# A change to a kernel

A Trainium2 kernel in raw Bass. Each change is traced through the code before it is run; then its result is given, and at the end why.

## The inputs

From the reference program:

~~~python
D_MODEL = 2048
BATCH = 1
SEQ = 256
DEPTH = 1
CHUNK = 64
D_MIX = D_MODEL
D_LRU = D_MIX // 2
N_LRU_HEADS = 8
LRU_HEAD_DIM = D_LRU // N_LRU_HEADS
D_SC = D_MIX - D_LRU
N_SC_GROUPS = 16
SC_GROUP_DIM = D_SC // N_SC_GROUPS
LRU_CONV_W = 4
SC_CONV_W = 3
RG_C = 8.0
D_FF = 5632
EPS = 1e-6
D_IN = 2 * D_LRU + 3 * D_SC
kernel_name = "hybrid_rglru_shortconv_macaron_block"
_drawn_inputs = setup_inputs
def setup_inputs(seed: int = 0) -> dict:
    key = jax.random.key(seed)
    ks = jax.random.split(key, 32)
    f32 = jnp.float32
    def nrm(k, shape, fan_in):
        return jax.random.normal(k, shape, f32) * (fan_in ** -0.5)
    def gain(k, shape):
        return 1.0 + 0.05 * jax.random.normal(k, shape, f32)
    L = DEPTH
    u = jax.random.uniform(ks[20], (L, D_LRU), f32, 0.9, 0.999)
    a0 = u ** (1.0 / RG_C)
    lam = jnp.log(a0) - jnp.log1p(-a0)
    return {
        "x": jax.random.normal(ks[0], (BATCH, SEQ, D_MODEL), f32),
        "ffn1_pre_g": gain(ks[1], (L, D_MODEL)),
        "ffn1_w_gate": nrm(ks[2], (L, D_MODEL, D_FF), D_MODEL),
        "ffn1_w_up": nrm(ks[3], (L, D_MODEL, D_FF), D_MODEL),
        "ffn1_w_down": nrm(ks[4], (L, D_FF, D_MODEL), D_FF),
        "ffn1_post_g": gain(ks[5], (L, D_MODEL)),
        "mix_pre_g": gain(ks[6], (L, D_MODEL)),
        "w_in": nrm(ks[7], (L, D_MODEL, D_IN), D_MODEL),
        "lru_conv_w": nrm(ks[8], (L, LRU_CONV_W, D_LRU), LRU_CONV_W),
        "lru_conv_b": 0.01 * jax.random.normal(ks[9], (L, D_LRU), f32),
        "lru_w_r": nrm(ks[10], (L, N_LRU_HEADS, LRU_HEAD_DIM, LRU_HEAD_DIM), LRU_HEAD_DIM),
        "lru_b_r": 0.01 * jax.random.normal(ks[11], (L, N_LRU_HEADS, LRU_HEAD_DIM), f32),
        "lru_w_i": nrm(ks[12], (L, N_LRU_HEADS, LRU_HEAD_DIM, LRU_HEAD_DIM), LRU_HEAD_DIM),
        "lru_b_i": 0.01 * jax.random.normal(ks[13], (L, N_LRU_HEADS, LRU_HEAD_DIM), f32),
        "lru_lambda": lam,
        "sc_conv_w": nrm(ks[14], (L, SC_CONV_W, D_SC), SC_CONV_W),
        "w_out": nrm(ks[15], (L, D_MIX, D_MODEL), D_MIX),
        "mix_post_g": gain(ks[16], (L, D_MODEL)),
        "ffn2_pre_g": gain(ks[17], (L, D_MODEL)),
        "ffn2_w_gate": nrm(ks[18], (L, D_MODEL, D_FF), D_MODEL),
        "ffn2_w_up": nrm(ks[19], (L, D_MODEL, D_FF), D_MODEL),
        "ffn2_w_down": nrm(ks[21], (L, D_FF, D_MODEL), D_FF),
        "ffn2_post_g": gain(ks[22], (L, D_MODEL)),
    }
def setup_inputs(seed=0):
    import zlib
    import numpy as np
    out = dict(_drawn_inputs(seed))
    spreads = {}
    factors = {'lru_conv_b': 3.309, 'lru_b_r': 64.0, 'lru_b_i': 52.549, 'ffn2_post_g': 3.577}
    for name, (base, spread) in spreads.items():
        noise = np.random.default_rng([zlib.crc32(name.encode()), seed]).standard_normal(out[name].shape)
        drawn = base * np.exp(spread * noise) if base else spread * noise
        out[name] = __import__('jax').numpy.asarray(drawn.astype(out[name].dtype))
    for name, factor in factors.items():
        out[name] = (out[name] * factor).astype(out[name].dtype)
    return out
~~~

## The kernel

This version passes the check below. Parts that the changes do not touch are left out, as marked.

~~~python
# ... lines 1 to 6 stand in the diff
GK = 2
SLOTS = 4
EPS = 1e-6
def hybrid_block_kernel(nc, x, f1_pre, f1_wg, f1_wu, f1_wd, f1_post, mix_pre, w_in, conv_w, conv_b,
                        w_r, b_r, w_i, b_i, lam, sc_w, w_out, mix_post, f2_pre, f2_wg, f2_wu, f2_wd,
                        f2_post, out):
    f32, f32r = mybir.dt.float32, mybir.dt.float32r
    ALU, ACT, AX = mybir.AluOpType, mybir.ActivationFunctionType, mybir.AxisListType
    ds = bass.ds
    D, F = f1_wg.shape[1], f1_wg.shape[2]
    DIN = w_in.shape[2]
    DL = lam.shape[1]
    HEADS = w_r.shape[1]
    TAPS_A, TAPS_B = conv_w.shape[1], sc_w.shape[1]
    T = TOK * P
    KD, KF = D // P, F // P
    MC = W // P
    NC = D // W
    FC = F // W
    JC = DL // W
    GP, GF = KD // GK, KF // GK
    assert x.shape == (1, T, D) and DIN == 5 * DL and 2 * DL == D and JC == 2 and HEADS == DL // P
    assert GP == 2 * SLOTS and GF == 22 and NC == 4
    four = [j % SLOTS for j in range(GP)]
    slots, starts = [], {}
    for name, n, pattern in (("up1", 2, four), ("down1", 1, four), ("in", 5 * JC, four),
                             ("out", NC, four), ("up2", 2, four), ("down2", 1, four)):
        starts[name] = len(slots)
        slots += pattern * n
    starts["end"] = len(slots)
    before, uses, last_use, count = [], [], [None] * SLOTS, [0] * SLOTS
    for g, s in enumerate(slots):
        before.append(last_use[s])
        count[s] += 1
        uses.append(count[s])
        last_use[s] = g
    class Place:
# ... lines 44 to 89 left out
    KK = list(range(GF)) + [GF - 2, GF - 1]
    for k in range(SLOTS, GF - 2, 2):
        KK += [k + 1, k]
    DS = tuple(g for g, k in enumerate(KK) if k % 2 == 0 and (SLOTS + 2 if g < GF else SLOTS) <= k < GF - 2)
    ND, NF_D = len(DS), (GF - 2 - SLOTS) // 2
    N1, N5, N6, N7, N2, N4, N3, N8 = range(8)
    S1, S2, S4, D1 = range(4)
    assert GF == 22 and NC == 4 and len(KK) == NU and NF_D == 8 and DS[-1] == NU - 1
    def lin(q, a, b):
        it, c = q
        return a * c + b if isinstance(it, int) else it * (TURN * a) + (a * c + b)
    def rows(w):
        return w[0].rearrange("(k p) n -> p k n", p=P)
    ffn_w = {0: (rows(f1_wg), rows(f1_wu), rows(f1_wd)), 1: (rows(f2_wg), rows(f2_wu), rows(f2_wd))}
    w_in_v, w_out_v = rows(w_in), rows(w_out)
    x_v, out_v = rows(x), rows(out)
    keep = nc.dram_tensor("resid_keep", [P, TOK, D], f32, kind="Internal").ap()
    ctx = ExitStack()
    with ctx:
        def sb(name, shape, dt=f32):
            return ctx.enter_context(nc.sbuf_tensor(name, shape, dt))
        def sem(name):
            return ctx.enter_context(nc.semaphore(name))
        ring_at = (nc.sbuf_base + 31) // 32 * 32
        raw = sb("raw", [P, SLOTS, GK, W])
        w_hi = sb("w_hi", [P, SLOTS, GK, W], f32r)
        w_lo = sb("w_lo", [P, SLOTS, GK, W], f32r)
        xT_hi = sb("xT_hi", [P, KD, T], f32r)
        xT_lo = sb("xT_lo", [P, KD, T], f32r)
        resid = sb("resid", [P, TOK, D])
        gpost = sb("gpost", [P, D])
        act_g = sb("act_g", [P, TOK, W])
        hid = sb("hid", [P, TOK, W])
        hid_x = sb("hid_x", [P, TOK, W])
        ident = sb("ident", [P, P])
        NB = 2 * KD + (TAPS_A + 4 + TAPS_B) * HEADS
# ... lines 126 to 132 stand in the diff
        power = sb("power", [P, TOK])
        soft = sb("soft", [P, 5, HEADS])
        sp4 = sb("sp4", [P, HEADS])
        sp8n = sb("sp8n", [P, HEADS])
        line = 512
        first = (nc.sbuf_base + 31) // 32 * 32
        region_at = first + (ring_at - first) % line
        region_size = 4 * 2 * KF * T
        sb("region", [P, (region_at - first + region_size) // 4])
        def at(name, shape, offset, dt=f32):
            size = 4
            for n in shape[1:]:
                size *= n
            assert offset + size <= region_size
            return nc.alloc_sbuf_tensor_at(name, shape, dt, offset=region_at + offset), offset + size
        hT_all, o = at("hT_all", [P, 2, KF, T], 0, f32r)
        hT_hi, hT_lo, o = hT_all[:, 0], hT_all[:, 1], o // 2
        hT32, _ = at("hT32", [P, KF, T], o)
        xf, o = at("xf", [P, n_forms, 2, P], 0, f32r)
        xf32, _ = at("xf32", [P, n_forms, 2, P], 0)
        x32, _ = at("x32", [P, KD, T], o)
        tsum, _ = at("tsum", [P, 2, 3, W], o)
        t_lo, o = at("t_lo", [P, 2, 3, W], o, f32r)
        act_x, o = at("act_x", [P, TOK, W], o)
        assert o <= 4 * KF * T
        def over(name, shape, dt, place):
            return nc.alloc_sbuf_tensor_at(name, shape, dt, offset=place)
        ring = 4 * SLOTS * GK * W
        resid_at = ring_at + 3 * ring + 2 * 4 * KD * T
        u_raw = [over(f"u_raw{n}", [P, 2, 4, W], f32, a) for n, a in enumerate((ring_at, resid_at))]
        u_lo = [over(f"u_lo{n}", [P, 2, 4, W], f32r, a) for n, a in enumerate((ring_at, resid_at))]
        u_hi = [over(f"u_hi{n}", [P, 2, 4, W], f32r, a) for n, a in enumerate((ring_at + 2 * ring, ring_at + ring))]
        t_hi = [over("t_hi0", [P, 3, W], f32r, resid_at + 4 * TOK * D),
                over("t_hi1", [P, 3, W], f32r, region_at + 4 * KF * T + 4 * (KF - 2 * MC) * T)]
        xT_at, gpost_at = ring_at + 3 * ring, resid_at + 4 * TOK * D
        xg = over("xg", [P, NF_D, 4, 2, P], f32r, xT_at)
# ... lines 169 to 199 left out
        xc, o = at("xc", [P, MC, T], o)
        rr, o = at("rr", [P, MC, T], o)
        ii, o = at("ii", [P, MC, T], o)
        gl0, o = at("gl0", [P, MC, T], o)
        gl1, o = at("gl1", [P, MC, T], o)
        xpad, o = at("xpad", [P, MC, pad + T], o)
        assert o <= 4 * KF * T
        o = 4 * KF * T + 4 * KD * T
        aa, o = at("aa", [P, MC, T], o)
        bb, o = at("bb", [P, MC, T], o)
        cc, o = at("cc", [P, MC, T], o)
        yc, o = at("yc", [P, MC, T], o)
        yy, o = at("yy", [P, MC, T], o)
        w_ri, o = at("w_ri", [P, 2, HEADS, P], o)
        gl = (gl0, gl1)
        ps = ctx.enter_context(nc.psum_tensor("ps", [P, 8 * W], f32))
        XP, HD = 4, 6
        def bank(n, width=W, start=0):
            if isinstance(n, int):
                return ps[:, n * W + start:n * W + start + width]
            return ps[:, ds(n * W + start, width)]
        def columns(n, width=W):
            return slice(n * width, n * width + width) if isinstance(n, int) else ds(n * width, width)
        def part(t):
            return slice(t * P, t * P + P)
        raw_full = [sem(f"raw_full{s}") for s in range(SLOTS)]
        hi_ready = sem("hi_ready")
        lo_ready = sem("lo_ready")
        w_used = sem("w_used")
        tok0_done = sem("tok0_done")
        x_in = [sem(f"x_in{k}") for k in range(TOK * NC)]
        table_in = sem("table_in")
        small_a_in, small_b_in = sem("small_a_in"), sem("small_b_in")
        heads_in, gpost_in = sem("heads_in"), sem("gpost_in")
        pool_set = sem("pool_set")
        pads_set = sem("pads_set")
        small_xp = sem("small_xp")
# ... lines 237 to 243 stand in the diff
        blk_hi = sem("blk_hi")
        blk_lo = sem("blk_lo")
        blk_sq = sem("blk_sq")
        tot_pre, mean_pre = sem("tot_pre"), sem("mean_pre")
        rstd_pre = sem("rstd_pre")
        silu_done = sem("silu_done")
        hid_done = sem("hid_done")
        hid_xp = sem("hid_xp")
        hT_hi_done = sem("hT_hi_done")
        hT_lo_done = sem("hT_lo_done")
        z_out = sem("z_out")
        z_xp = sem("z_xp")
        z_taken = sem("z_taken")
        step = sem("step")
        lam_neg = sem("lam_neg")
        lam_sig = sem("lam_sig")
        xc_ready = sem("xc_ready")
        head_mm = sem("head_mm")
        head_sig = sem("head_sig")
        tanh_done = sem("tanh_done")
        a_done = sem("a_done")
        sqrt_done = sem("sqrt_done")
        y_ready = sem("y_ready")
        y_hi = sem("y_hi")
        y_lo = sem("y_lo")
        stored = sem("stored")
        unit_raw = [sem(f"unit_raw{n}") for n in range(4)]
        pair_raw = {p: sem(f"pair_raw{p}") for p in SEVEN[1]}
        pair_sum = {p: sem(f"pair_sum{p}") for p in SEVEN[1]}
        pair_used = sem("pair_used")
        unit_hi, unit_lo = sem("unit_hi"), sem("unit_lo")
        unit_used = sem("unit_used")
        sums_done = sem("sums_done")
        t_hi_done, t_lo_done = sem("t_hi_done"), sem("t_lo_done")
        bank_done = sem("bank_done")
        m1_out = sem("m1_out")
# ... lines 280 to 343 left out
        BLOCKS = [(0, 0), (0, 1), (1, 0), (1, 1), (0, 2), (0, 3), (1, 2), (1, 3)]
        NBLK = len(BLOCKS)
# ... lines 346 to 371 left out
        def _(sync):
# ... lines 373 to 377 left out
            def load_gain(g, first=0, end=D):
                sync.dma_start(gpost[:, first:end], g[:, first:end].broadcast_to([P, end - first])).then_inc(gpost_in, 16)
# ... lines 380 to 390 left out
            def load_chunk(pl, w, c, js):
                for j in js:
                    load(pl, j, w[:, GK * j:GK * j + GK, columns(c)])
            def ffn(f):
                up, down = starts[f"up{f + 1}"], starts[f"down{f + 1}"]
                w_gate, w_up, w_down = ffn_w[f]
                for j in range(GP):
                    load_chunk(Place(up), w_gate, 0, [j])
                    for k in (X_LOADS[j] if f == 0 else ()):
                        t, c = BLOCKS[k]
                        sync.dma_start(resid[:, t, columns(c)], x_v[:, t, columns(c)]).then_inc(x_in[k], 16)
                if f == 0:
                    load_small_b()
                for j in range(GP):
                    load_chunk(Place(up + GP), w_up, 0, [j])
                    if f == 1 and j == 3:
                        sync.wait_ge(resid_new, 2 * NBLK)
# ... lines 408 to 432 left out
                for j in range(2 * SLOTS):
                    if j < SLOTS:
                        if j % 2 == 0:
                            sync.wait_ge(d_used, d_count(f, NU - 4 + j // 2))
                        sync.dma_start(raw[:, pl.slot(j)], w_down[:, GK * j:GK * j + GK, columns(2)]
                                       ).then_inc(raw_full[pl.slot(j)], 16)
                    else:
                        load(pl, j, w_down[:, GK * (j - SLOTS):GK * (j - SLOTS) + GK, columns(3)])
# ... lines 441 to 445 left out
            def load_half(f, w, q):
                it, c = q
                for p in ((2, 0, 1, 3, 4, 5, 6, 7) if c == 0 else range(GP)):
                    if c == 0 and p < 4:
# ... lines 450 to 452 left out
                        elif p == 2:
                            sync.wait_ge(blk_sq, NBLK * (2 * f + 1))
# ... lines 455 to 463 left out
                        if old[1] >= 0 and seven(old, r):
                            sync.wait_ge(pair_used, seven_count(f, old, r))
                        elif old[1] >= 0:
                            sync.wait_ge(unit_used, unit_count(f, old, r))
                        sync.dma_start(raw_u[:, B12], w[:, GK * p + 1, cols(1, 1)]).then_inc(pair_raw[p], 16)
                    if q[1] or p >= 4:
                        sync.wait_ge(unit_used, unit_count(f, q, p - 4))
                    if seven(q, p):
                        sync.dma_start(raw_u[:, B21:B22 + 1].rearrange("p n c -> p (n c)"),
                                       w[:, GK * p, cols(0, 2)]).then_inc(unit_raw[p % 4], 16)
                        sync.dma_start(raw_u[:, B11], w[:, GK * p + 1, cols(0, 1)]).then_inc(unit_raw[p % 4], 16)
                    else:
                        sync.dma_start(raw_u.rearrange("p (k n) c -> p k (n c)", k=GK),
                                       w[:, GK * p:GK * p + GK, cols(0, 2)]).then_inc(unit_raw[p % 4], 16)
            HEADS_LOAD = {(1, 4): (0, w_r), (2, 2): (1, w_i)}
            X_LOADS = ((0, 1), (2,), (3,), (4, 5, 6, 7), (), (), (), ())
            ffn(0)
            for q, (kind, jc) in enumerate(Z):
                for j in range(GP):
                    if (q, j) in HEADS_LOAD:
                        m, w = HEADS_LOAD[q, j]
                        sync.wait_ge(w_used, starts["in"])
                        sync.dma_start(w_ri[:, m], w[0].rearrange("h d e -> d h e")).then_inc(heads_in, 16)
                    elif (q, j) == (3, 0):
                        sync.wait_ge(fg_done, TOK * NC)
                        load_gain(mix_post)
                    load_chunk(Place(starts["in"] + GP * q), w_in_v, Z_COL[kind] // W + jc, [j])
            load_chunk(Place(starts["out"]), w_out_v, 0, range(GP))
            with sync.Fori(0, NC - 1) as it:
                load_chunk(Place(starts["out"] + GP, it, GP), w_out_v, it + 1, range(GP))
            ffn(1)
            for n in range(TOK * NC):
                t, c = n // NC, n % NC
                sync.wait_ge(resid_new, 2 * NBLK + n + 1)
                sync.dma_start(out_v[:, t, columns(c)], resid[:, t, columns(c)]).then_inc(stored, 16)
            sync.wait_ge(stored, 16 * TOK * NC)
# ... lines 500 to 513 stand in the diff
                for j in POOL_SPLITS[r]:
                    pool.wait_ge(hi_ready, pl.count(j))
                    pool.wait_ge(lo_ready, pl.count(j - 1))
                    s = pl.slot(j)
                    pool.tensor_tensor(w_lo[:, s], raw[:, s], w_hi[:, s].bitcast(f32), ALU.subtract
                                       ).then_inc(lo_ready, 1)
            def pre(r):
                pool.wait_ge(mean_pre, r + 1)
                pool.tensor_tensor(rstd[:, 1, :], mean[:, 1, :], power[:], ALU.pow).then_inc(rstd_pre, 1)
            def forms(f):
                for k, (t, c) in enumerate(BLOCKS):
                    pool.wait_ge(blk_lo, NBLK * 2 * f + k + 1)
                    tiles = slice(MC * c, MC * c + MC)
                    pool.tensor_tensor(x32[:, tiles, part(t)], xT_hi[:, tiles, part(t)].bitcast(f32),
                                       xT_lo[:, tiles, part(t)].bitcast(f32), ALU.add).then_inc(x32_done, 1)
                pool.wait_ge(x32_done, NBLK * (f + 1))
                def form(name, p):
                    return xf32[:, FORM[p, name]:FORM_END:6, 1]
                def tile(p, k, t):
                    return x32[:, 2 * p + k:KD:4, part(t)]
                base = NF * f
                pool.tensor_tensor(form("D1", 0), tile(0, 1, 0), tile(0, 1, 1), ALU.subtract).then_inc(form_sum, 1)
                pool.tensor_tensor(xf32[:, FORM[0, "D2"], 1], x32[:, 0, part(0)], x32[:, 0, part(1)], ALU.subtract
                                   ).then_inc(form_sum, 1)
                pool.tensor_tensor(form("D1", 1), tile(1, 1, 0), tile(1, 1, 1), ALU.subtract).then_inc(form_sum, 1)
                pool.tensor_tensor(form("D2", 1), tile(1, 0, 0), tile(1, 0, 1), ALU.subtract).then_inc(form_sum, 1)
                pool.tensor_tensor(form("S1", 0), tile(0, 1, 1), tile(0, 0, 1), ALU.add).then_inc(form_sum, 1)
                pool.wait_ge(form_sum, base + 5)
                pool.tensor_tensor(form("S2", 0), form("S1", 0), tile(0, 1, 0), ALU.subtract).then_inc(form_sum, 1)
                pool.wait_ge(form_sum, base + 6)
                pool.tensor_tensor(form("S4", 0), tile(0, 0, 0), form("S2", 0), ALU.subtract).then_inc(form_sum, 1)
                def one(name):
                    return xf32[:, FORM[3, name], 1]
                pool.tensor_tensor(one("S1"), x32[:, 7, part(1)], x32[:, 6, part(1)], ALU.add).then_inc(form_sum, 1)
                pool.wait_ge(form_sum, base + 8)
                pool.tensor_tensor(one("S2"), one("S1"), x32[:, 7, part(0)], ALU.subtract).then_inc(form_sum, 1)
                pool.wait_ge(form_sum, base + 9)
                pool.tensor_tensor(one("S4"), x32[:, 6, part(0)], one("S2"), ALU.subtract).then_inc(form_sum, 1)
            def pair_sums(f):
                for q in range(HALVES):
                    for p in SEVEN[q]:
                        first = W + 2 * W * (q // 2)
                        pool.wait_ge(pair_raw[p], pair_count(f, (0, q), p))
                        pool.dma_start(unit(u_raw, p)[:, B12], ffn_w[f][q % 2][:, GK * p + 1, first:first + W],
                                       accum_op=ALU.add).then_inc(pair_sum[p], 16)
            def down_pairs(f):
                for g in DS:
# ... lines 561 to 564 left out
                    pool.dma_start(d_raw[d_place(g)][:, B12], ffn_w[f][2][:, GK * KK[g] + 1, first:first + W],
                                   accum_op=ALU.add).then_inc(d_pair[n], 16)
# ... lines 567 to 575 left out
            post(1)
            splits(2)
            forms(1)
            pre(2)
            pair_sums(1)
            down_pairs(1)
            post(2)
        @block.scalar
        def _(act):
            sc = nc.scalar
            act.dma_start(small_a[:], f1_pre[0].rearrange("(k p) -> k p", p=P)).then_inc(small_a_in, 16)
            act.wait_ge(pool_set, 1)
            sc.activation(act_g[:, 0, 0:1], power[:, 0:1], ACT.Copy).then_inc(table_in, 1)
            act.wait_ge(table_in, 1)
            def split(pl, j):
                s = pl.slot(j)
                act.wait_ge(raw_full[s], pl.loaded(j))
                if not pl.first(j):
                    act.wait_ge(w_used, pl.freed(j))
                sc.copy(w_hi[:, s], raw[:, s]).then_inc(hi_ready, 1)
            def bank_square(n, t, out=act_g):
                sc.activation(out[:, t], bank(n * 2 + t), ACT.Square,
                              accum_out=sums[:, 0, t, (slice(n, n + 1) if isinstance(n, int) else ds(n, 1))]
                              ).then_inc(sq_done, 1)
            def last_square(d, t):
                if d != 1:
                    act.wait_ge(rest_added, TOK * NC * (d // 2) + 3 * TOK + t + 1)
                elif t == 0:
                    act.wait_ge(tok0_done, 1 + NC)
                else:
                    act.wait_ge(w_used, starts["up2"])
                bank_square(NC - 1, t)
            def block_hi(r, k):
                t, c = BLOCKS[k]
                act.wait_ge(blk_xp, NBLK * r + k + 1)
                for m in range(MC):
# ... lines 612 to 618 stand in the diff
                    if r:
                        act.wait_ge(resid_new, NBLK * (r - 1) + k + 1)
                    if k or r:
                        act.wait_ge(blk_sq, NBLK * r + k)
                    sc.activation(act_g[:, t], resid[:, t, columns(c)], ACT.Square,
                                  accum_out=sums[:, 1, t, c:c + 1]).then_inc(blk_sq, 1)
            def hand_over(r):
                pl = Place(starts[PHASE[r]])
                act.wait_ge(cst_ready, min(r, 1) + 1)
                for what, n in order(HI_FIRST if r == 0 else HI):
                    if what == "split":
                        split(pl, n)
                    elif what == "hi":
                        block_hi(r, n)
                    else:
                        last_square(r - 1, n)
            def hidden_copy(f, r, src, first, t):
                act.wait_ge(hid_xp, r)
                tiles = slice(first, first + MC) if isinstance(first, int) else ds(first, MC)
                sc.copy(hT32[:, tiles, part(t)], bank(src).rearrange("p (m q) -> p m q", q=P)).then_inc(hT_out, 1)
            def pair_copy(f, q, n, src=XB):
                t, k = n // 2, n % 2
                it, c = q
                i = c // 2 - 1
                r = ROUNDS * f + TOK + 2 * TOK * i + n + 1
                first = MC * (1 + 2 * i + k)
                if not isinstance(it, int):
                    r, first = it * (TURN * TOK) + r, it * (TURN * MC) + first
                hidden_copy(f, r, src, first, t)
            def form_hi_of(f, *ns):
                for n in ns:
                    act.wait_ge(form_sum, NF * f + n + 1)
                    sc.copy(xf[:, FORMS[n], 0], xf32[:, FORMS[n], 1]).then_inc(form_hi, 1)
            FORMS_AT = {GP + 5: (0, 1), GP + 6: (2,), GP + 7: (3,)}
            def first_chunks(f):
                pl = Place(starts[f"up{f + 1}"])
# ... lines 655 to 666 left out
                for t in range(TOK):
                    sc.activation(act_g[:, t], bank(t), ACT.Silu, scale=rstd[:, 1, t:t + 1]).then_inc(silu_done, 1)
# ... lines 669 to 697 left out
            def gate_silu(f, q):
                if q[1] % 2:
                    act.wait_ge(evac, lin(q, EVAC, EVAC * HALVES * f))
                    for t in range(TOK):
                        sc.activation(half((0, 0))[t][:], half((0, 0))[t][:], ACT.Silu, scale=rstd[:, 1, t:t + 1]
# ... lines 703 to 733 left out
            def hidden_hi(f, b):
                r = ROUNDS * f + (TOK if b == 0 else TOK + 2 * TOK * ((b + 1) // 2))
                act.wait_ge(hT_out, r)
                tiles = slice(MC * b, MC * b + MC)
                sc.copy(hT_hi[:, tiles], hT32[:, tiles]).then_inc(hT_hi_done, 1)
            def summed_chunks(g0, n_groups, hook):
                with act.Fori(0, NC - 1) as it:
# ... lines 741 to 747 left out
            def ffn(f):
# ... lines 749 to 785 left out
                for c in range(2):
                    for t in range(TOK):
                        act.wait_ge(rest_added, TOK * NC * f + TOK * c + t + 1)
# ... lines 789 to 803 left out
                for c in range(2):
                    act.wait_ge(fg_done, TOK * NC * 2 * f + TOK * (c + 1))
                    for t in range(TOK):
                        sc.copy(bank(2 * c + t), kept(c)[:, t]).then_inc(kept_out, 1)
                for t in range(TOK):
                    act.wait_ge(rest_added, TOK * NC * f + 2 * TOK + t + 1)
# ... lines 810 to 832 left out
            def z_scale(q):
# ... lines 834 to 838 left out
                for t in range(TOK):
                    sc.activation(hid[:, t], bank(2 * (q % 2) + t), ACT.Copy, scale=rstd[:, 1, t:t + 1]
# ... lines 841 to 855 left out
            def gates(jc, what, ms):
                for m in ms:
                    hd = jc * MC + m
# ... lines 859 to 871 left out
                if what == "root":
                    act.wait_ge(tanh_done, MC * (jc + 1))
# ... lines 874 to 883 left out
            def mixer_steps(q, j):
# ... lines 885 to 887 left out
                    z_take(Z_TAKE[q, j])
                if (q, j) in Z_SCALE:
                    z_scale(Z_SCALE[q, j])
                for jc, what, ms in GATES.get((q, j), ()):
                    gates(jc, what, ms)
                if (q, j) in Y_PART:
                    n = Y_PART[q, j]
                    act.wait_ge(y_ready, n + 1)
                    sc.copy(hT_hi[:, MC * n:MC * n + MC, :], yy[:]).then_inc(y_hi, 1)
            ffn(0)
            hand_over(1)
            for q in range(1, NZ):
                for j in range(GP):
                    mixer_steps(q, j)
                    split(Place(starts["in"] + GP * q), j)
            for j in range(GP):
                mixer_steps(NZ, j)
                split(Place(starts["out"]), j)
            summed_chunks(starts["out"], GP, 3)
            ffn(1)
            last_square(2, 0)
            last_square(2, 1)
        @block.vector
        def _(dve):
            ve = nc.vector
            steps = [0]
            def chain(ins):
                steps[0] += 1
                ins.then_inc(step, 1)
                dve.wait_ge(step, steps[0])
            def split(pl, j):
                s = pl.slot(j)
                dve.wait_ge(hi_ready, pl.count(j))
                ve.tensor_tensor(w_lo[:, s], raw[:, s], w_hi[:, s].bitcast(f32), ALU.subtract
                                 ).then_inc(lo_ready, 1)
            def gain_bank(d, n, t):
# ... lines 924 to 937 stand in the diff
                    dve.wait_ge(resid_back, 32 * (d // 2 + 1))
                    if c < 2:
                        dve.wait_ge(kept_out, 2 * TOK * (d // 2) + TOK * c + t + 1)
                dve.wait_ge(fg_done, TOK * NC * d + TOK * c + t + 1)
                ve.scalar_tensor_tensor(out=resid[:, t, columns(c)], in0=bank(2 * c + t),
                                        scalar=rstd[:, 0, t:t + 1], in1=resid[:, t, columns(c)],
# ... lines 944 to 951 stand in the diff
                                                  in1=xT_hi[:, f, part(t)].bitcast(f32),
                                                  op0=ALU.mult, op1=ALU.subtract)
                ins.then_inc(blk_lo, 1)
            def hand_over(r):
                pl = Place(starts[PHASE[r]])
                for what, n in order((LO_FIRST, LO_REST, LO)[r]):
                    if what == "split":
                        if n - 1 in POOL_SPLITS[r]:
                            dve.wait_ge(lo_ready, pl.count(n - 1))
                        split(pl, n)
                    elif what == "lo":
                        block_lo(r, n)
                    elif what == "post":
                        post_norm(r - 1, n)
                    elif what == "rest":
                        add_rest(0, n, NC - 1)
                    elif what == "bank":
                        gain_bank(r - 1, NC - 1, n)
                    else:
# ... lines 971 to 977 stand in the diff
                dve.wait_ge(w_used, starts[f"up{f + 1}"] + 2 * GP)
                dve.wait_ge(silu_done, TOK * (f + 1))
                for t in range(TOK):
                    ve.scalar_tensor_tensor(out=hid[:, t], in0=bank(2 + t), scalar=rstd[:, 1, t:t + 1],
                                            in1=act_g[:, t], op0=ALU.mult, op1=ALU.mult).then_inc(hid_done, 1)
            def pair_hidden(f, q, t):
                dve.wait_ge(act_ready, lin(q, 1, TOK * PAIRS * f + t))
                dve.wait_ge(evac, lin(q, EVAC, EVAC * (HALVES * f + 1)))
                ve.scalar_tensor_tensor(out=half(q)[t][:], in0=half(q)[t][:], scalar=rstd[:, 1, t:t + 1],
                                        in1=half((0, 0))[t][:], op0=ALU.mult, op1=ALU.mult).then_inc(pair_hid, 1)
            def hidden_lo(f, b):
                dve.wait_ge(hT_hi_done, FC * f + b + 1)
                if b >= 2:
                    dve.wait_ge(d_form, 8 * f + (8 if b >= FC - 2 else 4))
                tiles = slice(MC * b, MC * b + MC)
                ve.tensor_tensor(hT_lo[:, tiles], hT32[:, tiles], hT_hi[:, tiles].bitcast(f32), ALU.subtract
                                 ).then_inc(hT_lo_done, 1)
            def form_lo_of(f, *ns):
                for n in ns:
                    dve.wait_ge(form_hi, NF * f + n + 1)
                    if n in (4, 5, 7, 8):
                        dve.wait_ge(form_sum, NF * f + n + 2)
                    ve.tensor_tensor(xf[:, FORMS[n], 1], xf32[:, FORMS[n], 1], xf[:, FORMS[n], 0].bitcast(f32),
                                     ALU.subtract).then_inc(form_lo, 1)
            FORMS_AT = {GP + 5: (0, 1), GP + 6: (2,), GP + 7: (3,)}
            def first_chunks(f):
                pl = Place(starts[f"up{f + 1}"])
                for j in range(GP, 2 * GP):
                    if j == GP + 4:
                        pre_norm(2 * f)
                    if f == 0 and j in (GP + 5, GP + 7):
                        softplus(("lambda", "series")[j == GP + 7])
                    split(pl, j)
                    form_lo_of(f, *FORMS_AT.get(j, ()))
            def half_lo(f, q, p):
                dve.wait_ge(unit_hi, unit_count(f, q, p))
# ... lines 1014 to 1034 left out
            def bank_sums(f, q, js):
                e = [product(q, b) for b in range(4)]
                base, banks = EVAC * HALVES * f, 5 * HALVES * f
                for j in js:
                    if j == 0:
                        dve.wait_ge(m1_out, lin(q, 1, HALVES * f + 1))
                        dve.wait_ge(bank_done, lin(q, 5, banks + 2))
                        ins = ve.tensor_tensor(e[1], bank(M6), e[0], ALU.add)
                    elif j == 1:
                        dve.wait_ge(evac, lin(q, EVAC, base + 1))
                        dve.wait_ge(unit_used, unit_count(f, q, LAST_SEVEN))
                        ins = ve.tensor_tensor(e[2], e[1], bank(M7), ALU.subtract)
                    elif j == 2:
                        dve.wait_ge(bank_done, lin(q, 5, banks + 4))
                        ins = ve.tensor_tensor(e[0], bank(M2), e[0], ALU.add)
                    elif j == 3:
                        dve.wait_ge(evac, lin(q, EVAC, base + 2))
                        ins = ve.tensor_tensor(e[1], bank(M3), e[1], ALU.subtract)
                    elif j == 4:
                        dve.wait_ge(bank_done, lin(q, 5, banks + 5))
                        ins = ve.tensor_tensor(e[3], bank(M5), e[2], ALU.subtract)
                    elif j == 5:
                        dve.wait_ge(evac, lin(q, EVAC, base + 4))
                        ins = ve.tensor_tensor(e[1], bank(M5), e[1], ALU.add)
                    else:
                        dve.wait_ge(evac, lin(q, EVAC, base + 5))
                        dve.wait_ge(unit_used, unit_count(f, q, GP - 1))
                        ins = ve.tensor_tensor(e[2], bank(M4), e[2], ALU.add)
                    ins.then_inc(evac, 1)
# ... lines 1064 to 1099 left out
            def summed_chunks(d, g0, n_groups, hook):
                with dve.Fori(0, NC - 1) as it:
# ... lines 1102 to 1177 left out
            def down_form(f, n, late=False):
# ... lines 1179 to 1191 left out
                if n == S1:
                    ins = ve.tensor_tensor(form(S1), tile(1, 1), tile(0, 1), ALU.add)
                elif n == S2:
                    ins = ve.tensor_tensor(form(S2), form(S1), tile(1, 0), ALU.subtract)
                elif n == S4:
                    ins = ve.tensor_tensor(form(S4), tile(0, 0), form(S2), ALU.subtract)
                else:
                    ins = ve.tensor_tensor(form(D1), tile(1, 0), tile(1, 1), ALU.subtract)
                ins.then_inc(d_form, 1)
# ... lines 1201 to 1211 left out
            def down_sums(f, p):
                b = d_raw[d_place(p)]
                dve.wait_ge(d_full[p % 4], d_loaded(f, p))
                if u1_by_dve(f, p):
                    dve.wait_ge(d_b12[pair_sem(f, p)], d_pairs(f, p))
                    ve.tensor_tensor(b[:, B12], b[:, B12], b[:, B11], ALU.add).then_inc(d_u1, 1)
# ... lines 1218 to 1220 left out
                if p == GF + 3:
                    dve.wait_ge(fg_done, TOK * NC * 2 * f + 2 * TOK)
# ... lines 1223 to 1231 left out
            def down_rest(f, pair):
# ... lines 1233 to 1238 left out
                ve.tensor_tensor(n12, total(N6), n11, ALU.add).then_inc(rest_ready, 1)
# ... lines 1240 to 1245 left out
            def add_rest(f, t, c):
# ... lines 1247 to 1255 left out
                elif t == 0:
                    dve.wait_ge(tok0_done, (1 + NC) * f + 1)
                else:
                    dve.wait_ge(w_used, pl.count(2 * SLOTS - 1))
                ve.tensor_tensor(bank(2 * c + t), bank(2 * c + t), rest_of[c // 2][:, t, c % 2], ALU.add
                                 ).then_inc(rest_added, 1)
            def softplus(what):
                s, q, neg, w, w2 = (soft[:, n] for n in range(5))
                if what == "lambda":
# ... lines 1265 to 1268 left out
                    chain(ve.tensor_scalar(neg, lam_t, -1.0, None, ALU.mult))
                    ve.tensor_tensor(s, lam_t, neg, ALU.min).then_inc(lam_neg, 1)
                elif what == "series":
                    dve.wait_ge(lam_sig, 1)
                    chain(ve.tensor_scalar(w, q, -1.0, 2.0, ALU.mult, ALU.add))
                    chain(ve.reciprocal(w, w))
                    chain(ve.tensor_tensor(w, w, q, ALU.mult))
                    chain(ve.tensor_tensor(w2, w, w, ALU.mult))
                    chain(ve.tensor_scalar(s, w2, 1 / 17, None, ALU.mult))
                    for k in range(7, 0, -1):
                        chain(ve.scalar_tensor_tensor(out=s, in0=s, scalar=1 / (2 * k + 1), in1=w2,
                                                      op0=ALU.add, op1=ALU.mult))
                else:
                    chain(ve.scalar_tensor_tensor(out=s, in0=s, scalar=1.0, in1=w, op0=ALU.add, op1=ALU.mult))
                    chain(ve.tensor_scalar(neg, neg, 0.0, 4.0, ALU.max, ALU.mult))
                    chain(ve.scalar_tensor_tensor(out=sp4[:], in0=s, scalar=8.0, in1=neg,
                                                  op0=ALU.mult, op1=ALU.add))
                    chain(ve.tensor_scalar(sp8n[:], sp4[:], -2.0, None, ALU.mult))
            def conv(dst, m, first_col, taps, weights, bias, done=None):
                for k in range(taps):
                    src = xpad[:, m, first_col + k:first_col + k + T]
                    wk = cst[:, weights + HEADS * k:weights + HEADS * k + 1]
                    if k == 0 and bias is not None:
                        ins = ve.tensor_scalar(dst[:, m], src, wk, bias, ALU.mult, ALU.add)
                    elif k == 0:
                        ins = ve.tensor_scalar(dst[:, m], src, wk, None, ALU.mult)
                    else:
                        ins = ve.scalar_tensor_tensor(out=dst[:, m], in0=src, scalar=wk, in1=dst[:, m],
                                                      op0=ALU.mult, op1=ALU.add)
                    if k == taps - 1 and done is not None:
                        ins.then_inc(done, 1)
                    else:
                        chain(ins)
            def lru_conv(jc, m):
                hd = jc * MC + m
                dve.wait_ge(z_taken, 2 * Z.index(("lru", jc)) + 2)
                if jc:
                    dve.wait_ge(head_mm, MC * jc)
                conv(xc, m, 0, TAPS_A, CONV_W + hd, cst[:, CONV_B + hd:CONV_B + hd + 1], xc_ready)
            def lru(jc, what):
                if what == "ix":
                    dve.wait_ge(head_sig, jc * MC + MC)
                    chain(ve.tensor_tensor(ii[:], ii[:], xc[:], ALU.mult))
                elif what == "b":
                    dve.wait_ge(sqrt_done, jc + 1)
                    chain(ve.scalar_tensor_tensor(out=bb[:], in0=aa[:], scalar=1.0, in1=bb[:],
                                                  op0=ALU.add, op1=ALU.mult))
                    chain(ve.tensor_tensor(bb[:], bb[:], ii[:], ALU.mult))
                elif what[0] == "s":
                    for m in (int(what[1]), int(what[1]) + 1):
                        chain(ve.tensor_tensor_scan(out=yc[:, m], data0=aa[:, m], data1=bb[:, m], initial=0.0,
                                                    op0=ALU.mult, op1=ALU.add))
                else:
                    if jc:
                        dve.wait_ge(y_lo, jc)
                    ve.tensor_tensor(yy[:], yc[:], gl[jc][:], ALU.mult).then_inc(y_ready, 1)
            def z_take(q):
# ... lines 1326 to 1333 left out
                for h in range(2):
                    src = bank(XP + h).rearrange("p (m q) -> p m q", q=T)
                    dst = slice(2 * h, 2 * h + 2)
                    if kind == "x":
                        ve.tensor_tensor(xpad[:, dst, pad:], src, cc[:, dst], ALU.mult).then_inc(z_taken, 1)
                    else:
                        ve.tensor_tensor(yy[:, dst], src, yc[:, dst], ALU.mult).then_inc(z_taken, 1)
# ... lines 1341 to 1343 left out
            def short_conv(jc, m):
                ft = jc * MC + m
# ... lines 1346 to 1348 left out
            LRU_CONV = {(Z.index(("lru", jc)) + 2, 1 + m): (jc, m) for jc in range(JC) for m in range(MC)}
# ... lines 1350 to 1355 left out
            def mixer_steps(q, j):
# ... lines 1357 to 1366 left out
                if (q, j) in Y_PART:
                    n = Y_PART[q, j]
                    dve.wait_ge(y_hi, n + 1)
                    ve.tensor_tensor(hT_lo[:, MC * n:MC * n + MC, :], yy[:],
                                     hT_hi[:, MC * n:MC * n + MC, :].bitcast(f32), ALU.subtract).then_inc(y_lo, 1)
# ... lines 1372 to 1385 left out
            for t in range(TOK):
                add_rest(1, t, NC - 1)
                post_norm(2, t)
                gain_bank(2, NC - 1, t)
                for c in range(NC):
                    update(2, NC * t + c, t, c)
        @block.tensor
        def _(pe):
# ... lines 1394 to 1421 left out
            def block_transpose(r, k):
                t, c = BLOCKS[k]
                if r:
                    pe.wait_ge(resid_new, NBLK * (r - 1) + k + 1)
                else:
                    pe.wait_ge(x_in[k], 16)
                for m in range(MC):
# ... lines 1429 to 1431 left out
            def first_chunk(r):
                pl = Place(starts[PHASE[r]])
                def mm(k, h):
# ... lines 1435 to 1437 left out
                    pe.wait_ge(blk_lo, NBLK * r + k + 1)
# ... lines 1439 to 1450 left out
                for k in range(2, NBLK):
                    mm(k, 0)
                    if k + 2 < NBLK:
                        block_transpose(r, k + 2)
                    mm(k, 1)
            def summed_chunks(g0, n_groups, r):
# ... lines 1457 to 1461 left out
                with pe.Fori(0, NC - 2) as it:
                    chunk(Place(g0 + n_groups, it, n_groups), it + 1)
                chunk(Place(g0 + (NC - 1) * n_groups), NC - 1, r)
            def hidden_transpose(f, t):
# ... lines 1466 to 1468 left out
                for m in range(MC):
                    last = te.transpose(bank(XB, P, m * P), hid[:, t, m * P:m * P + P], ident[:])
                last.then_inc(hid_xp, 1)
            def pair_transpose(f, q, n, dst):
# ... lines 1473 to 1476 left out
                for m in range(MC):
# ... lines 1478 to 1594 left out
            def down_unit(f, g):
# ... lines 1596 to 1625 left out
                elif first:
                    pe.wait_ge(fg_done, TOK * NC * 2 * f + 2 * TOK)
# ... lines 1628 to 1659 left out
            def z_transpose(q):
# ... lines 1661 to 1663 left out
                for t in range(TOK):
                    for m in range(MC):
# ... lines 1666 to 1668 left out
            def head_products(jc, ms):
                for m in ms:
                    hd = jc * MC + m
# ... lines 1672 to 1715 left out
def kernel(**inputs):
    import numpy as _np
    import concourse.bacc as _bacc
    from concourse import mybir as _mybir
    from concourse.bass_utils import run_bass_kernel_spmd as _run
# ... lines 1721 to 1731 left out
~~~

## The check

Each version is built for the chip and then run in the instruction-level simulator with its race detector on. The run must end, and the outputs must be finite and agree with the reference within bounds. A version can fail by a data race, a semaphore race, a deadlock, NaN or inf, wrong values, a read of memory that it has not written, or a refusal by the build. The simulator fills memory that was never written with NaN and refuses most reads of bytes that still belong to an earlier tile.

## Change 1, to the kernel above

~~~diff
--- before.py
+++ after.py
@@ -1,6 +1,7 @@
 import concourse.bass as bass
 from concourse import mybir
 from contextlib import ExitStack
+import math
 P = 128
 TOK = 2
 W = 512
@@ -126,7 +127,7 @@
         small_a = sb("small_a", [KD, P])
         small_b = sb("small_b", [NB, P])
         cst = sb("cst", [P, KD + NB])
-        sums = sb("sums", [P, 2, TOK, NC])
+        sums = sb("sums", [P, 2, TOK, NC + 1])
         tot = sb("tot", [P, 2, TOK])
         mean = sb("mean", [P, 2, TOK])
         rstd = sb("rstd", [P, 2, TOK])
@@ -237,7 +238,8 @@
         cst_ready = sem("cst_ready")
         sq_done = sem("sq_done")
         fg_done = sem("fg_done")
-        tot_post, mean_post = sem("tot_post"), sem("mean_post")
+        tot_post = sem("tot_post")
+        eps_set = sem("eps_set")
         rstd_post = sem("rstd_post")
         resid_new = sem("resid_new")
         blk_xp = sem("blk_xp")
@@ -500,14 +502,15 @@
         @block.gpsimd
         def _(pool):
             pool.memset(power[:], -0.5).then_inc(pool_set, 1)
+            pool.memset(sums[:, 0, :, NC:], D * EPS).then_inc(eps_set, 1)
             pool.memset(ident[:], 0.0).then_inc(pool_set, 1)
             pool.wait_ge(pool_set, 2)
             pool.affine_select(out=ident[:], in_=ident[:], compare_op=ALU.not_equal, fill=1.0, base=0,
                                pattern=[[-1, P]], channel_multiplier=1).then_inc(pool_set, 1)
             def post(d):
                 for t in range(TOK):
-                    pool.wait_ge(mean_post, TOK * d + t + 1)
-                    pool.tensor_tensor(rstd[:, 0, t:t + 1], mean[:, 0, t:t + 1], power[:, 0:1],
+                    pool.wait_ge(tot_post, TOK * d + t + 1)
+                    pool.tensor_tensor(rstd[:, 0, t:t + 1], tot[:, 0, t:t + 1], power[:, 0:1],
                                        ALU.pow).then_inc(rstd_post, 1)
             def splits(r):
                 pl = Place(starts[PHASE[r]])
@@ -612,7 +615,8 @@
                     f = MC * c + m
                     ins = sc.activation(xT_hi[:, f, part(t)], bank(2 * c + t, P, m * P), ACT.Copy,
                                         scale=cst[:, r * KD + f:r * KD + f + 1])
-                ins.then_inc(blk_hi, 1)
+                    if m % 2:
+                        ins.then_inc(blk_hi, 1)
             def block_squares(r, j):
                 for k in (2 * j, 2 * j + 1):
                     t, c = BLOCKS[k]
@@ -924,14 +928,12 @@
                 dve.wait_ge(sq_done, n * TOK + (TOK * NC * d + t + 1))
                 dve.wait_ge(gpost_in, 16 * ((1, 3, 4)[d] + (d != 1 and n >= 2)))
                 out = kept(n)[:, t] if d != 1 and n < 2 else bank(n * 2 + t)
-                ve.tensor_tensor(out, bank(n * 2 + t), gpost[:, columns(n)], ALU.mult).then_inc(fg_done, 1)
+                ve.scalar_tensor_tensor(out=out, in0=bank(n * 2 + t), scalar=math.sqrt(D if d == 1 else D / 4),
+                                        in1=gpost[:, columns(n)], op0=ALU.mult, op1=ALU.mult).then_inc(fg_done, 1)
             def post_norm(d, t):
-                k = 1 if d == 1 else 4
                 dve.wait_ge(sq_done, TOK * NC * d + TOK * (NC - 1) + t + 1)
+                dve.wait_ge(eps_set, 1)
                 ve.reduce_sum(tot[:, 0, t:t + 1], sums[:, 0, t], axis=AX.X).then_inc(tot_post, 1)
-                dve.wait_ge(tot_post, TOK * d + t + 1)
-                ve.tensor_scalar(mean[:, 0, t:t + 1], tot[:, 0, t:t + 1], k / D, k * EPS, ALU.mult, ALU.add
-                                 ).then_inc(mean_post, 1)
             def update(d, n, t, c):
                 dve.wait_ge(rstd_post, TOK * d + t + 1)
                 if d != 1:
@@ -944,8 +946,9 @@
                                         op0=ALU.mult, op1=ALU.add).then_inc(resid_new, 1)
             def block_lo(r, k):
                 t, c = BLOCKS[k]
-                dve.wait_ge(blk_hi, NBLK * r + k + 1)
                 for m in range(MC):
+                    if m % 2 == 0:
+                        dve.wait_ge(blk_hi, MC // 2 * (NBLK * r + k) + m // 2 + 1)
                     f = MC * c + m
                     ins = ve.scalar_tensor_tensor(out=xT_lo[:, f, part(t)], in0=bank(2 * c + t, P, m * P),
                                                   scalar=cst[:, r * KD + f:r * KD + f + 1],
@@ -971,7 +974,7 @@
                         update(r - 1, n, *BLOCKS[n])
             def pre_norm(r):
                 dve.wait_ge(blk_sq, NBLK * (r + 1))
-                ve.reduce_sum(tot[:, 1, :], sums[:, 1], axis=AX.X).then_inc(tot_pre, 1)
+                ve.reduce_sum(tot[:, 1, :], sums[:, 1, :, 0:NC], axis=AX.X).then_inc(tot_pre, 1)
                 dve.wait_ge(tot_pre, r + 1)
                 ve.tensor_scalar(mean[:, 1, :], tot[:, 1, :], 1 / D, EPS, ALU.mult, ALU.add).then_inc(mean_pre, 1)
             def hidden(f):
~~~

### Trace

1. The hunks in order:
 - `import math` is added.
 - `sums` grows from NC to NC+1 columns, 64 to 80 bytes per partition.
 - `mean_post` goes and `eps_set` comes.
 - GpSimd gains a memset of `sums[:, 0, :, NC:]`, and `post` reads `tot` instead of `mean` under `tot_post`.
 - `block_hi` increments `blk_hi` at m=1 and m=3 (ScalarE reads of bank 2c+t).
 - `gain_bank` becomes a `scalar_tensor_tensor` with a sqrt factor.
 - `post_norm` loses its `tensor_scalar` and waits on `eps_set`.
 - `block_lo` waits inside its loop.
 - `pre_norm` narrows its reduce to `0:NC`.

2. Shape and space. `sums` adds 16 bytes per partition. `region_at` is recomputed from `nc.sbuf_base`, and the `over` places derive from `ring_at` and `resid_at`, which are allocated before `sums`, so their offsets do not move. Rounding of `region_at` to a 512-byte line could add at most one line. The growth is small and the total cannot be formed here.

3. Do the new `sums` bytes have a writer before their first read? `pool.memset(sums[:, 0, :, NC:], D * EPS)` writes column 4 for t=0 and 1, value 2048e-6 = 0.002048. Its only printed reader is `ve.reduce_sum(tot[:, 0, t:t + 1], sums[:, 0, t], ...)`, which sits behind `dve.wait_ge(eps_set, 1)`. One increment, never cleared, so the wait holds for d = 0, 1, 2. The ScalarE accumulators write `slice(n, n + 1)` or `ds(n, 1)` with n at most 3, so column 4 survives. Row 1, column 4 is never written, and `pre_norm` now reads only `0:NC`. Closed.

4. Does the memset disturb its neighbours on GpSimd? It stands between the `power` memset and the `ident` memset. `pool_set` still receives two increments before `pool.wait_ge(pool_set, 2)`, and the new instruction increments only `eps_set`. ScalarE's wait for `pool_set` 1 is met by the first of the two memsets, that of `power`, and that pair of increments existed in the same form. The diff alters neither increment nor wait.

5. Is the arithmetic preserved? Let S be the sum of squares.
 - Old, d=1: rstd = (S/D + EPS)^-0.5. New: (S + D·EPS)^-0.5, which is smaller by sqrt(D). `gain_bank` now multiplies by `math.sqrt(D)` = 45.25, so the product agrees.
 - Old, d=0 or 2: k=4 gives (4(S/D + EPS))^-0.5, half the usual. New factor sqrt(D/4) = 22.63, which is sqrt(D)/2. It agrees.
 - `update` computes bank·rstd + resid with `rstd[:, 0, t:t + 1]`, so factor and reciprocal root meet there. The squares are taken before the gain: `dve.wait_ge(sq_done, ...)` precedes the product. The scale does not enter S.

6. Is the new product legal? `scalar_tensor_tensor` has in0 in PSUM, in1 in SBUF, a float scalar, and an fp32 output into PSUM or `kept`. One PSUM tensor input is within the limit, and the output is 4-byte. `fg_done` still gets one increment per call.

7. What went with the removed `tensor_scalar`? The waits on `tot_post` TOK·d+t+1 and the increment of `mean_post` go from VectorE. GpSimd now waits for that same `tot_post` count, and VectorE issues two reduces per d, so counts run 1,2 / 3,4 / 5,6. Is `tot[:, 0, t]` overwritten while GpSimd reads it? VectorE's `update(d, ...)` waits `rstd_post` TOK·d+t+1, which the `pow` posts on completion, before the reduce of d+1. The old VectorE read of `tot` has gone as well. Closed. Left-out lines may name `mean_post`; no printed line does.

8. `blk_hi` counts. MC = 512/128 = 4, so each block posts 2.
 - r=0, k=0: `block_lo` waits 1 at m=0 and 2 at m=2.
 - r=1, k=3: waits 2·11+1 = 23 and 24, the increments after m=1 and m=3 of the twelfth block.
 - r=2, k=7: waits 47 and 48, the last two of 48.
 ScalarE's queue is strict FIFO, as the Trainium skill's PSUM page states, and m=0 stands ahead of m=1; the increment hangs on the m=1 instruction itself. For the bytes of `xT_hi`, the two-tile grain matches its reader. No count can starve, so no deadlock arises here. Other waiters on `blk_hi` could sit in left-out lines; none is printed.

9. Which PSUM accesses overlap now? ScalarE reads `bank(2 * c + t, P, m * P)`, and VectorE's `block_lo` reads the same expression as in0. For k=0, t=0, c=0: columns m·128 to m·128+127 of bank 0. Four tiles of 128 fp32 are 512 columns, 2048 bytes, exactly one 2 KiB bank. All four m share one bank, on all 128 partitions.

10. Formerly the only increment followed m=3, so VectorE entered the bank after ScalarE left it. Now after m=1 of block 0 completes, `blk_hi` = 1 and VectorE may start m=0 (columns 0 to 127) while ScalarE runs m=2 (columns 256 to 383) and then m=3. Does anything else hold VectorE until 2? The wait for 2 comes only at m=2, after VectorE's m=0 and m=1 have been issued. Does anything hold ScalarE's m=2 behind VectorE? `block_hi` contains a single wait, on `blk_xp`, before its loop. Neither side orders the pair.

11. Do disjoint columns, or two reads, make the overlap harmless? The Trainium skill's PSUM page says no: two engines on the same bank and quadrant at once raise `PSUM_COLLISION`, a ScalarE read with a VectorE read included, even at disjoint columns, and colliding readers can get wrong data. Both operands span every quadrant. The same pairing recurs for k=3 (t=1, c=1, bank 3) and k=7 (bank 7), and for each r. When VectorE reaches `block_lo` late the overlap may be missed in time, but no semaphore forbids it.

12. Weighing. The epsilon column, the moved factor and the counts close. The overlap in step 10 is unordered in the printed code and exists from the first block of the first hand-over. ScalarE continues directly to m=2 as VectorE is released, so the overlap is likely wherever VectorE is waiting. The remaining doubt is whether the detector counts a read against a read in one bank. The forecast is an unordered PSUM bank conflict between ScalarE's `block_hi` and VectorE's `block_lo`.

Verdict before the run: it fails with a data race (chance of passing: 36 in 100).

### Result

The version failed with a data race.

~~~text
PsumBankConflict: PSUM bank conflict (core 0): DVE READ(ps) and the earlier Activation READ(ps) both use PSUM bank 0, partitions 0-31, and nothing orders them: the earlier instruction is Activation instruction #7 and engine DVE is only synchronized with Activation instructions through #5.
Prior Instruction I-2036 : ACT Activation out=[dt.float32r@xT_hi_set+768:[[4096, 128], [1, 128]]] in=[dt.float32@ps_set+384:[[4096, 128], [1, 128]], 0, dt.float32@cst_set+3:[[136, 128], [1, 1]], 0] func=ActivationFunctionType.Copy  update:S[blk_hi]++1
Current Instruction I-4339 : DVE TensorScalarPtr wait:S[blk_hi]>=1 out=[dt.float32r@xT_lo_set:[[4096, 128], [1, 128]]] in=[dt.float32@ps_set:[[4096, 128], [1, 128]], dt.float32@cst_set:[[136, 128], [1, 1]], dt.float32@xT_hi_set:[[4096, 128], [1, 128]]] op0=AluOpType.mult reverse0=False op1=AluOpType.subtract reverse1=False apply_transpose=False is_tensor_scalar_addr=False is_scalar_tensor_tensor=True is_tensor_tensor_scan=False negate_second_output=False 
  Fil
~~~

## Trying a fix

Steps 10 and 11 found this: DVE at `ps` offset 0 (m=0), released by `blk_hi>=1`, meets Activation #7 at offset 384 (m=3); only #5 is synchronized. The message is cut. VectorE must await the whole bank; restoring one increment per block also suits any unprinted waiter.

~~~diff
--- before.py
+++ after.py
@@ -616,6 +616,5 @@
                     ins = sc.activation(xT_hi[:, f, part(t)], bank(2 * c + t, P, m * P), ACT.Copy,
                                         scale=cst[:, r * KD + f:r * KD + f + 1])
-                    if m % 2:
-                        ins.then_inc(blk_hi, 1)
+                ins.then_inc(blk_hi, 1)
             def block_squares(r, j):
                 for k in (2 * j, 2 * j + 1):
@@ -947,7 +946,6 @@
             def block_lo(r, k):
                 t, c = BLOCKS[k]
+                dve.wait_ge(blk_hi, NBLK * r + k + 1)
                 for m in range(MC):
-                    if m % 2 == 0:
-                        dve.wait_ge(blk_hi, MC // 2 * (NBLK * r + k) + m // 2 + 1)
                     f = MC * c + m
                     ins = ve.scalar_tensor_tensor(out=xT_lo[:, f, part(t)], in0=bank(2 * c + t, P, m * P),
~~~

One increment after m=3 and one wait before the loop put all four ScalarE reads of a bank ahead of VectorE's first. Counts are 1 to 24 over three hand-overs, so no wait starves. The epsilon column and the sqrt factor stay. A second fault could still show in the shorter `tot_post` chain or in left-out readers of `sums`, but the printed orders there close, so a pass is likely. Chance of passing: 90 in 100.

The patched version passed the check.

The run confirms that one increment and one wait per block clear the conflict and that nothing it hid fails the check; a chip was not run. The patch cures the fault and gives up the half-block overlap, so that part of change 1 is taken back. "VectorE must await the whole bank" is too strong: ScalarE's later reads could instead wait for VectorE. "Any unprinted waiter" rests on left-out lines.

## Why change 1 failed

The deciding rule is on the Trainium skill's PSUM page: two engines on one bank and quadrant at the same time collide, a ScalarE read with a VectorE read included, at disjoint columns too. Before the change, the single increment after ScalarE's last tile of the block protected these lines. By that page a chip would be harmed whenever the reads overlap: a hardware error and mostly wrong read data. No chip was run.

The trace in hindsight. Steps 9 to 11 decided it, and they hold.

Step 2 is false where it says "the `over` places derive from `ring_at` and `resid_at`"; the second entry of `t_hi` is placed at `region_at + 4 * KF * T + ...`, so that one follows `region_at`. The slip does not touch the outcome.

The failing run settles step 12's doubt: the detector does count a read against a read. The patched version keeps the `sums` column, the moved factor and the dropped `mean_post`, and it passed, so the run bears out the outcome of steps 3 to 7 in the simulator. The clause on other waiters on `blk_hi` in step 8 rested on left-out lines.

To carry over. When a semaphore increment is moved earlier so that a second engine can start on part of a PSUM tile, check whether the first engine's remaining accesses share a bank and any quadrant with the second engine's: disjoint columns, and even reads on both sides, do not make the overlap safe.
